# A change to a kernel

A Trainium2 kernel in raw Bass. Each change is traced through the code before it is run; then its result is given, and at the end why.

## The inputs

From the reference program:

~~~python
D_MODEL = 1024
BATCH = 1
SEQ = 512
DEPTH = 1
N_META = 16
D_SSD = D_MODEL
D_CONF = D_MODEL
D_MIX = D_SSD + D_CONF
SSD_HEADDIM = 64
SSD_HEADS = D_SSD // SSD_HEADDIM
SSD_GROUPS = 4
SSD_HPG = SSD_HEADS // SSD_GROUPS
SSD_STATE = 128
SSD_CONV = 4
SSD_CHUNK = 128
D_XBC = D_SSD + 2 * SSD_GROUPS * SSD_STATE
CONF_KERNEL = 31
D_IN = D_SSD + D_XBC + SSD_HEADS + 2 * D_CONF
PEER_HEADS = 8
PEER_NKEYS = 128
PEER_EXPERTS = PEER_NKEYS * PEER_NKEYS
PEER_DKEY = 256
PEER_TOPK = 16
PEER_BLOCK = 256
EPS = 1e-5
HEAD_DIM = 64
N_Q_HEADS = 8
N_KV_HEADS = 2
Q_REP = N_Q_HEADS // N_KV_HEADS
ATTN_WIDTH = N_Q_HEADS * HEAD_DIM
KV_WIDTH = N_KV_HEADS * HEAD_DIM
WINDOW = 128
ATTN_BLOCK = 128
N_GMLP_GROUPS = 8
GMLP_WIDTH = D_MODEL - ATTN_WIDTH
GMLP_GROUP_DIM = GMLP_WIDTH // N_GMLP_GROUPS
CHUNK = 128
MIX_WIDTH = ATTN_WIDTH + GMLP_WIDTH
IN_WIDTH = ATTN_WIDTH + 2 * KV_WIDTH + 2 * GMLP_WIDTH
N_EXPERTS = 32
TOP_K = 4
D_FF = D_MODEL
SWIGLU_LIMIT = 7.0
SWIGLU_ALPHA = 1.702
def setup_inputs(seed=0):
    out = dict(first_inputs(seed))
    for name, value in second_inputs(seed + 1).items():
        if name != "x":
            out[name + "_2"] = value
    return out
def setup_inputs(seed=0):
    import zlib
    import numpy as np
    out = dict(_drawn_inputs(seed))
    spreads = {}
    factors = {'ssd_conv_b': 2.778,
     'ssd_D': 10.657,
     'conf_conv_b': 3.146,
     'conf_ln_g': 2.779,
     'conf_ln_b': 5.152,
     'b_in_2': 3.62,
     'sinks_2': 49.815,
     'ln_v_g_2': 6.527,
     'ln_v_b_2': 24.121,
     'b_spatial_2': 4.153,
     'b_router_2': 4.347,
     'b_gate_2': 8.0,
     'b_up_2': 8.0,
     'b_down_2': 6.364,
     'ln2_b_2': 2.852,
     'ssd_norm_w': 2.751,
     'norm_ffn_w': 2.884,
     'b_out_2': 2.699}
    for name, (base, spread) in spreads.items():
        noise = np.random.default_rng([zlib.crc32(name.encode()), seed]).standard_normal(out[name].shape)
        drawn = base * np.exp(spread * noise) if base else spread * noise
        out[name] = __import__('jax').numpy.asarray(drawn.astype(out[name].dtype))
    for name, factor in factors.items():
        out[name] = (out[name] * factor).astype(out[name].dtype)
    return out
~~~

## The kernel

This version passes the check below. Parts that the changes do not touch are left out, as marked.

~~~python
from contextlib import ExitStack
import concourse.bass as bass
from concourse import mybir
F32 = mybir.dt.float32
F32R = mybir.dt.float32r
I32 = mybir.dt.int32
U32 = mybir.dt.uint32
ACT = mybir.ActivationFunctionType
ALU = mybir.AluOpType
AX = mybir.AxisListType
P = 128
D = 1024
KD = D // P
T = 512
M = T // P
META = 16
TA = T + META
# ... lines 18 to 20 left out
HEADS = 16
# ... lines 22 to 24 left out
CONV = 4
CK = 31
COL_XBC, COL_DT, COL_A, COL_G = 1024, 3072, 3088, 4112
PH = 8
TOPK = 16
NK = 128
ds = bass.ds
def chained(eng, sem, start=0):
# ... lines 33 to 38 left out
class Stage:
# ... lines 40 to 49 left out
    def sb(self, name, shape, dt=F32):
        return self.ctx.enter_context(self.nc.sbuf_tensor(f"{self.name}_{name}", shape, dt))
    def ps(self, name, shape, dt=F32):
        return self.ctx.enter_context(self.nc.psum_tensor(f"{self.name}_{name}", shape, dt))
    def sem(self, name):
        self.sems.append(self.nc.alloc_semaphore(f"{self.name}_{name}"))
        return self.sems[-1]
# ... lines 57 to 79 left out
def stage_norm_in(nc, c, a):
    with Stage(nc, "norm") as s:
# ... lines 82 to 90 left out
        chain, turned, copied = s.sem("chain"), s.sem("turned"), s.sem("copied")
# ... lines 92 to 145 left out
def stage_project(nc, c, a):
    w_in = rows(a["w_in"][0])
    with Stage(nc, "proj") as s:
# ... lines 149 to 155 left out
        sg = s.sb("sg", [P, 2, TA])
        pad = CK - 1 - META
        gated = s.sb("gated", [P, 2, pad + TA])
        raw = s.sb("raw", [P, 2, CONV - 1 + TA])
# ... lines 160 to 163 left out
        ps = s.ps("ps", [P, 8, 512])
# ... lines 165 to 168 left out
        sig, g_ready, chain = s.sem("sig"), s.sem("g_ready"), s.sem("chain")
# ... lines 170 to 175 left out
        with s.block() as block:
# ... lines 177 to 261 left out
            def _(dve):
# ... lines 263 to 270 left out
                bias = dtb[:].unsqueeze(1).to_broadcast([P, M, HEADS])
# ... lines 272 to 370 left out
def stage_ssd(nc, c, a):
    CH = M + 1
    with Stage(nc, "ssd") as s:
# ... lines 374 to 401 left out
        def cols(ch):
# ... lines 403 to 593 left out
def stage_out_proj(nc, c, a, name, yT, w_dram, kt, resid, resid_scale, bias=None):
    RING = 4
    with Stage(nc, name) as s:
# ... lines 597 to 601 left out
        res_in, bias_in, used, done, chain = (s.sem(n) for n in ("res_in", "bias_in", "used", "done", "chain"))
# ... lines 603 to 646 left out
def stage_token_norm(nc, c, a, name, dst, dstT=None, centre=False, norm=True, row_w=None, row_b=None, col_w=None,
                     save=None):
    src = c.h
    with Stage(nc, name) as s:
# ... lines 651 to 656 left out
        (w_in, summed, meaned, centred, squared, var, root, inv, scaled, turned, copied, saved, chain) = (
            s.sem(n) for n in ("w_in", "summed", "meaned", "centred", "squared", "var", "root", "inv", "scaled",
                               "turned", "copied", "saved", "chain"))
        n_w = 16 * sum(v is not None for v in (row_w, row_b, col_w))
        with s.block() as block:
            @block.sync
            def _(sp):
                if row_w is not None:
                    sp.dma_start(rw[:], row_w.to_broadcast([P, D])).then_inc(w_in, 16)
                if row_b is not None:
                    sp.dma_start(rb[:], row_b.to_broadcast([P, D])).then_inc(w_in, 16)
# ... lines 668 to 675 left out
            def _(act):
                if not norm:
                    return
                if centre:
                    for m in range(M):
                        act.activation(junk[:, m % 2, :], src[:, m, :], ACT.Copy, accum_out=stat[:, 0, m:m + 1]).then_inc(summed, 1)
# ... lines 682 to 691 left out
            def _(dve):
                step = chained(dve, chain)
                if norm:
                    if centre:
                        dve.wait_ge(summed, M)
                        step(dve.tensor_scalar(stat[:, 0, :], stat[:, 0, :], 1.0 / D, None, ALU.mult))
                        for m in range(M):
                            dve.tensor_scalar(dst[:, m, :], src[:, m, :], stat[:, 0, m:m + 1], None,
                                              ALU.subtract).then_inc(centred, 1)
                    dve.wait_ge(squared, M)
                    dve.tensor_scalar(stat[:, 1, :], stat[:, 1, :], 1.0 / D, EPS, ALU.mult, ALU.add).then_inc(var, 1)
# ... lines 703 to 719 left out
                for i in range(2 * M):
                    m, h = i // 2, i % 2
                    dve.wait_ge(turned, i + 1)
# ... lines 723 to 730 left out
            def _(pe):
                if dstT is None:
                    return
                for i in range(2 * M):
# ... lines 735 to 741 left out
                    t.then_inc(turned, 1)
def stage_peer_scores(nc, c, a):
    NQ = 2 * PH
    with Stage(nc, "score") as s:
# ... lines 746 to 755 left out
        hi = s.sb("hi", [P, PH, TOPK], U32)
        posf = s.sb("posf", [P, 2, PH, TOPK])
        gate = s.sb("gate", [P, PH, TOPK])
        total = s.sb("total", [P, PH])
        eq = s.sb("eq", [P, PH, TOPK, TOPK])
        pick = s.sb("pick", [P, 3, PH * TOPK])
# ... lines 762 to 765 left out
        (keys_in, q_done, q_taken, s_done, s_taken, s_used, chain, centred, exped, picks, turned, copied) = (
            s.sem(n) for n in ("keys_in", "q_done", "q_taken", "s_done", "s_taken", "s_used", "chain", "centred",
                               "exped", "picks", "turned", "copied"))
        wq = rows(a["peer_w_query"][0])
        LOW = -3.0e38
        with s.block() as block:
# ... lines 772 to 779 left out
            def _(pe):
# ... lines 781 to 802 left out
                for m in range(M):
# ... lines 804 to 808 left out
                    t.then_inc(turned, 1)
# ... lines 810 to 812 left out
            def _(act):
                for n in range(NQ):
                    act.wait_ge(q_done, n + 1)
                    act.activation(qT[:, n, :], q_ps[:, n % 2, :], ACT.Copy).then_inc(q_taken, 1)
                def take(m):
                    if m >= 2:
                        act.wait_ge(s_used, m - 1)
                    for b in range(4):
                        act.wait_ge(s_done, 4 * m + b + 1)
                        act.activation(S[:, m % 2, 4 * b:4 * b + 4, :], s_ps[:, b, :, :], ACT.Copy).then_inc(s_taken, 1)
                take(0)
                for m in range(M):
# ... lines 825 to 827 left out
                    act.activation(gate[:], gate[:], ACT.Exp).then_inc(exped, 1)
                    act.wait_ge(turned, m + 1)
                    act.activation(c.idxT[:, :, m * P:m * P + P], t_ps[:, 0:3, :], ACT.Copy).then_inc(copied, 1)
            @block.vector
            def _(dve):
# ... lines 833 to 847 left out
                for m in range(M):
# ... lines 849 to 857 left out
                    dve.tensor_tensor(gate[:], best[:], best[:, :, 0:1].to_broadcast([P, PH, TOPK]),
                                      ALU.subtract).then_inc(centred, 1)
# ... lines 860 to 864 left out
                    if m >= 1:
                        dve.wait_ge(turned, m)
# ... lines 867 to 882 left out
def stage_gate_matrix(nc, c, a):
    U = 4
    with Stage(nc, "gates") as s:
# ... lines 886 to 888 left out
        ps = s.ps("ps", [P, 2, U, NK])
# ... lines 890 to 892 left out
        with s.block() as block:
# ... lines 894 to 905 left out
            def _(pe):
                pe.sem_inc(g_done, 2)
# ... lines 908 to 915 left out
            def _(act):
                act.sem_inc(taken, 2)
                for b in range(BATCHES):
                    if b >= 2:
                        act.wait_ge(saved[b % 2], 16 * (b // 2))
                    with act.Fori(0, per) as q:
                        for u in range(2):
                            act.wait_ge(g_done, q * 2 + (2 * per * b + u + 3))
                            act.activation(out[:, b % 2, :, ds(q * (2 * U) + u * U, U)],
                                           ps[:, u, :, :].rearrange("p t i -> p i t"), ACT.Copy).then_inc(taken, 1)
# ... lines 926 to 932 left out
def stage_peer_experts(nc, c, a):
    G = 4
# ... lines 935 to 938 left out
    with Stage(nc, "experts") as s:
# ... lines 940 to 946 left out
        hid = s.sb("hid", [P, G, T])
        hid_hi = s.sb("hid_hi", [P, G, T], F32R)
        hid_lo = s.sb("hid_lo", [P, G, T], F32R)
# ... lines 950 to 956 left out
        with s.block() as block:
            @block.sync
            def _(sp):
                def load_wd(e0):
                    sp.dma_start(wd[:], wd_d[:, :, ds(e0, G * P)]).then_inc(wd_in, 16)
                def load_gt(k0):
                    sp.dma_start(gt[:].rearrange("p b (i t) -> p b i t", t=TB), g_d[:, :, ds(k0, G), :]).then_inc(gt_in, 16)
                def load_wu(k0):
                    sp.dma_start(wu[:], wu_d[:, ds(k0, G), :]).then_inc(wu_in, 16)
# ... lines 966 to 978 left out
            def _(pe):
                with pe.Fori(0, N) as it:
                    for j in range(G):
                        pe.wait_ge(wd_h, it * G + (j + 1))
                        pe.wait_ge(wd_l, it * G + (j + 1))
                        for k in range(KD):
                            hi, lo = tile(wd_hi, j)[:, k, :], tile(wd_lo, j)[:, k, :]
# ... lines 986 to 990 left out
                    for y in range(8):
# ... lines 992 to 994 left out
                        for j in range(G):
# ... lines 996 to 998 left out
                            hi, lo = hid_hi[:, j, m * P:m * P + P], hid_lo[:, j, m * P:m * P + P]
# ... lines 1000 to 1005 left out
            def _(act):
                def split_wd(nth, j):
                    act.wait_ge(wd_in, nth * 16 + 16)
                    act.activation(tile(wd_hi, j), tile(wd, j), ACT.Copy).then_inc(wd_h, 1)
                def group(it, last):
                    for j in range(G):
                        act.wait_ge(h_done, it * G + (j + 1))
                        act.activation(hid[:, j, :], H[:, j, :], ACT.Gelu).then_inc(gelued, 1)
                        act.wait_ge(wu_in, it * 16 + 16)
                        act.activation(wu_hi[:, j, :], wu[:, j, :], ACT.Copy).then_inc(wu_h, 1)
                        act.wait_ge(gated, it * G + (j + 1))
                        act.activation(hid_hi[:, j, :], hid[:, j, :], ACT.Copy).then_inc(hid_h, 1)
# ... lines 1018 to 1026 left out
            def _(dve):
                def split_wd(nth, j):
                    dve.wait_ge(wd_h, nth * G + (j + 1))
                    dve.tensor_tensor(tile(wd_lo, j), tile(wd, j), tile(wd_hi, j).bitcast(F32),
                                      ALU.subtract).then_inc(wd_l, 1)
                def group(it, last):
                    dve.wait_ge(gt_in, it * 16 + 16)
                    for j in range(G):
# ... lines 1035 to 1038 left out
                        dve.tensor_tensor(wu_lo[:, j, :], wu[:, j, :], wu_hi[:, j, :].bitcast(F32),
                                          ALU.subtract).then_inc(wu_l, 1)
                        dve.wait_ge(hid_h, it * G + (j + 1))
                        dve.tensor_tensor(hid_lo[:, j, :], hid[:, j, :], hid_hi[:, j, :].bitcast(F32),
                                          ALU.subtract).then_inc(hid_l, 1)
# ... lines 1044 to 1052 left out
                dve.sem_inc(added, 1)
# ... lines 1054 to 1058 left out
def stage_split_x(nc, c):
    with Stage(nc, "splitx") as s:
        high, low = s.sem("high"), s.sem("low")
        with s.block() as block:
            @block.scalar
            def _(act):
                for k in range(KD):
                    act.activation(c.x_hi[:, k, :], c.hT[:, k, :], ACT.Copy).then_inc(high, 1)
            @block.vector
            def _(dve):
                for k in range(KD):
                    dve.wait_ge(high, k + 1)
                    dve.tensor_tensor(c.x_lo[:, k, :], c.hT[:, k, :], c.x_hi[:, k, :].bitcast(F32),
                                      ALU.subtract).then_inc(low, 1)
AH = 8
AJ = 4
# ... lines 1075 to 1078 left out
EXPERTS = 32
EK = 4
BLOCKS = (T * EK) // P + EXPERTS - 1
NBLK = BLOCKS + 1
LIMIT, SWIGLU = 7.0, 1.702
ROWS = T * EK
def stage_project2(nc, c, a):
    w_d = rows(a["w_in_2"])
    with Stage(nc, "proj2") as s:
# ... lines 1088 to 1094 left out
        ps = s.ps("ps", [P, 8, 512])
# ... lines 1096 to 1100 left out
        with s.block() as block:
            @block.sync
            def _(sp):
                sp.dma_start(rb[:], a["b_in_2_row"].to_broadcast([P, P + 512])).then_inc(rb_in, 16)
                for i, (lo, hi) in enumerate(parts):
                    sp.dma_start(w[:, :, lo:hi], w_d[:, :, lo:hi]).then_inc(w_in[i], 16)
# ... lines 1107 to 1134 left out
            def _(act):
# ... lines 1136 to 1139 left out
                for i, (out, t) in enumerate(chans):
                    act.wait_ge(done, 5 + i + 1)
                    act.activation(out, ps[:, 5 + i % 3, :], ACT.Identity if i < 5 else ACT.Gelu_apprx_tanh,
                                   bias=cb[:, t:t + 1]).then_inc(taken, 1)
# ... lines 1144 to 1171 left out
def stage_attention(nc, c, a):
    W2 = 2 * P
    with Stage(nc, "attn") as s:
# ... lines 1175 to 1191 left out
        with s.block() as block:
# ... lines 1193 to 1212 left out
            def _(pe):
                def scores(i):
                    n, j = i // AJ, i % AJ
                    lo, width = span(n)
# ... lines 1217 to 1223 left out
                def turn(i):
# ... lines 1225 to 1232 left out
                    x.then_inc(turned, 1)
# ... lines 1234 to 1263 left out
            def _(act):
                def exps(i):
                    lo, width = span(i // AJ)
                    b = i % 2
                    act.wait_ge(maxed, i + 1)
                    for t in range(2):
                        act.activation(sc[:, b, t, lo:lo + width], sc[:, b, t, lo:lo + width], ACT.Exp,
                                       bias=top[:, b, t, 0:1], accum_out=top[:, b, t, 2:3])
                        ins = act.activation(top[:, b, t, 1:2], sink[:, t, i % AJ:i % AJ + 1], ACT.Exp, bias=top[:, b, t, 0:1])
                    ins.then_inc(exped, 1)
                def copies(i):
                    act.wait_ge(turned, i + 1)
                    if i >= 2:
                        act.wait_ge(o_done, i - 1)
                    if i < AJ:
                        act.activation(pT[:, i % 2, 1:4:2, :], X[:, i % 2, 1:4:2, :], ACT.Copy).then_inc(pt_ok, 1)
                    else:
                        act.activation(pT[:, i % 2, :, :], X[:, i % 2, :, :], ACT.Copy).then_inc(pt_ok, 1)
                def outs(i):
                    n, j = i // AJ, i % AJ
                    act.wait_ge(o_done, i + 1)
                    act.activation(c.mixT[:, j, n * P:n * P + P], O[:, i % 2, 0:P], ACT.Copy).then_inc(o_taken, 1)
# ... lines 1286 to 1295 left out
            def _(dve):
                step = chained(dve, chain)
                def maxes(i):
                    n, j, b = i // AJ, i % AJ, i % 2
                    lo, width = span(n)
                    dve.wait_ge(s_done, i + 1)
                    if i >= 2:
                        dve.wait_ge(turned, i - 1)
# ... lines 1304 to 1311 left out
                def norms(i):
                    b = i % 2
                    lo, width = span(i // AJ)
# ... lines 1315 to 1335 left out
def stage_route(nc, c, a):
    ME = [P, M, EXPERTS]
    with Stage(nc, "route") as s:
# ... lines 1339 to 1345 left out
        gate = s.sb("gate", [P, M, EK])
# ... lines 1347 to 1367 left out
        ps = s.ps("ps", [P, 8, 512])
# ... lines 1369 to 1374 left out
        with s.block() as block:
            @block.sync
            def _(sp):
                sp.dma_start(wr[:], rows(a["w_router_2"][0])).then_inc(wr_in, 16)
                sp.dma_start(br[:], a["b_router_2"].to_broadcast([P, EXPERTS])).then_inc(br_in, 16)
# ... lines 1380 to 1402 left out
            def _(pe):
# ... lines 1404 to 1420 left out
                t.then_inc(turned, 1)
# ... lines 1422 to 1430 left out
            def _(act):
                act.wait_ge(shifted, 1)
                act.activation(gate[:], gate[:], ACT.Exp).then_inc(exped, 1)
                act.wait_ge(turned, 1)
                act.activation(geT[:], ps[0:EXPERTS, 3, :].rearrange("e (m t) -> e m t", m=M), ACT.Copy).then_inc(gt_ok, 1)
            @block.vector
            def _(dve):
# ... lines 1438 to 1449 left out
                dve.tensor_tensor(gate[:], v8[:, :, 0:EK], v8[:, :, 0:1].to_broadcast([P, M, EK]),
                                  ALU.subtract).then_inc(shifted, 1)
# ... lines 1452 to 1462 left out
                step(dve.tensor_reduce(tot[:], gate[:], AX.X, ALU.add))
                step(dve.reciprocal(tot[:], tot[:]))
                step(dve.tensor_tensor(gate[:], gate[:], tot[:].unsqueeze(2).to_broadcast([P, M, EK]), ALU.mult))
                step(dve.tensor_tensor(hg[:], hot[:], gate[:].rearrange("p m k -> p (m k)").unsqueeze(2)
                                       .to_broadcast([P, M * EK, EXPERTS]), ALU.mult))
# ... lines 1468 to 1472 left out
                step(dve.tensor_copy(cnt[:], ps[:, 2, 0:EXPERTS]))
# ... lines 1474 to 1478 left out
                step(dve.tensor_tensor(start[:], end[:], nb[:], ALU.subtract))
                step(dve.tensor_scalar(rank[:], ps[:, 1, 0:M * EXPERTS].rearrange("p (m e) -> p m e", m=M), -1.0, None, ALU.add))
# ... lines 1481 to 1488 left out
                step(dve.tensor_tensor(hg[:].rearrange("p (m k) e -> p m k e", m=M), hot4,
                                       rank[:].unsqueeze(2).to_broadcast([P, M, EK, EXPERTS]), ALU.mult))
# ... lines 1491 to 1493 left out
                dve.tensor_copy(entry[:, :, 2], gate[:].rearrange("p m k -> p (m k)").bitcast(I32)).then_inc(dest_ok, 1)
                step(dve.tensor_tensor(ecmp[:], end[0:1, :].unsqueeze(1).to_broadcast([1, NBLK, EXPERTS]),
                                       c.count[0:1, 0:NBLK].unsqueeze(2).to_broadcast([1, NBLK, EXPERTS]), ALU.is_le))
                step(dve.tensor_reduce(ownf[:], ecmp[:], AX.X, ALU.add))
                step(dve.tensor_scalar(ownf[:], ownf[:], float(EXPERTS - 1), None, ALU.min))
                step(dve.tensor_copy(c.owner[0:1, 0:NBLK], ownf[:]))
                step(dve.tensor_copy(c.owner[0:1, NBLK:NBLK + 1], end[0:1, EXPERTS - 1:EXPERTS]))
                for i in range(2 * M):
                    m, n = i // 2, i % 2
                    dve.wait_ge(b_done, i + 1)
                    out = c.h[:, m, n * 512:n * 512 + 512]
                    dve.scalar_tensor_tensor(out=out, in0=out, scalar=ALPHA, in1=ps[:, 4 + i % 4, :],
                                             op0=ALU.mult, op1=ALU.add).then_inc(b_taken, 1)
def stage_experts(nc, c, a):
    CHUNK = 512
    HT = 4
# ... lines 1510 to 1543 stand in the diff
        def owner_of(eng, j):
            return eng.value_load(c.owner[0:1, ds(j, 1)], min_val=0, max_val=EXPERTS - 1)
        def chunk_of(it, u, q):
            i = CHUNKS * u + q
            return i % RAW, it * (2 * CHUNKS // RAW) + i // RAW
# ... lines 1549 to 1564 stand in the diff
                        j = it * 2 + u
# ... lines 1566 to 1578 stand in the diff
                n = n_blocks(pool)
                def gather(j, b):
                    pool.tensor_copy(slot[:, b, :], c.slots[:, ds(j, 1), :].rearrange("p o w -> p (o w)")).then_inc(slotted, 1)
                    pool.wait_ge(slotted, j + 1)
                    pool.sem_inc(paced, 1)
                    pool.indirect_dma_start(out=xg[:, b, :], out_offset=None, in_=c.h_rows[:, :],
                                            in_offset=bass.IndirectOffsetOnAxis(ap=slot[:, b, 0:1].bitcast(U32), axis=0),
                                            bounds_check=T - 1, oob_is_err=False).then_inc(gathered[b], 16)
                gather(0, 0)
                with pool.Fori(0, NBLK // 2) as it:
                    for u in range(2):
                        j = it * 2 + u
# ... lines 1591 to 1597 stand in the diff
                                                    in_=y[:, u, :], in_offset=None, bounds_check=ROWS - 1,
                                                    oob_is_err=False).then_inc(stored, 16)
                            pool.wait_ge(stored, j * 16 + 16)
            @block.tensor
            def _(pe):
                n = n_blocks(pe)
                def turn(b, nth):
                    pe.wait_ge(gathered[b], nth * 16 + 16)
                    for h in range(2):
# ... lines 1607 to 1647 stand in the diff
            def _(act):
                n = n_blocks(act)
                def high(it, u, p, first=False):
                    r, nth = chunk_of(it, u, p // 2)
                    if p % 2 == 0:
# ... lines 1653 to 1677 stand in the diff
                with act.Fori(0, NBLK // 2) as it:
# ... lines 1679 to 1693 stand in the diff
                                ins = act.activation(y[:, u, b * CHUNK:(b + 1) * CHUNK], Y[:, b, :], ACT.Copy,
                                                     scale=slot[:, u, 2:3].bitcast(F32))
                            ins.then_inc(y_ok, 1)
            @block.vector
            def _(dve):
                n = n_blocks(dve)
# ... lines 1700 to 1734 stand in the diff
                with dve.Fori(0, NBLK // 2) as it:
# ... lines 1736 to 1755 stand in the diff
        r = s.sb("r", [P, M, EK, D])
        loaded = [s.sem(f"loaded{m}") for m in range(M)]
        chain = s.sem("chain")
        src = c.pair_rows.rearrange("(m p k) d -> p m k d", p=P, k=EK)
        with s.block() as block:
            @block.sync
            def _(sp):
                for m in range(M):
                    sp.dma_start(r[:, m, :, :], src[:, m, :, :]).then_inc(loaded[m], 16)
# ... lines 1765 to 1771 left out
def program(nc, a, out):
    with ExitStack() as ctx:
# ... lines 1774 to 1783 left out
        with ExitStack() as peer:
            c.peer(peer)
            with ExitStack() as tmp:
                xn = c.sb(tmp, "xn", [P, M, D])
# ... lines 1788 to 1796 left out
def second_block(nc, c, a, out):
    with ExitStack() as mix:
        c.second(mix)
        stage_project2(nc, c, a)
        stage_attention(nc, c, a)
        stage_out_proj(nc, c, a, "out2", c.mixT, a["w_out_2"], KD, None, ALPHA, bias=a["b_out_2"])
# ... lines 1803 to 1809 left out
class Common:
    def __init__(self, nc, ctx):
        self.nc = nc
        self.ident = self.sb(ctx, "ident", [P, P])
# ... lines 1814 to 1817 left out
    def sb(self, ctx, name, shape, dt=F32):
        return ctx.enter_context(self.nc.sbuf_tensor(f"all_{name}", shape, dt))
# ... lines 1820 to 1826 left out
        self.x_hi = self.sb(ctx, "x_hi", [P, KD, T], F32R)
        self.x_lo = self.sb(ctx, "x_lo", [P, KD, T], F32R)
    def second(self, ctx):
# ... lines 1830 to 1835 left out
    def routed(self, ctx):
# ... lines 1837 to 1839 left out
        self.h_rows = self.nc.dram_tensor("h_rows", [T, D], F32, kind="Internal").ap()
        self.pair_rows = self.nc.dram_tensor("pair_rows", [ROWS, D], F32, kind="Internal").ap()
# ... lines 1842 to 1850 left out
def layout(inputs):
    import numpy as np
    v = {k: np.asarray(x) for k, x in inputs.items()}
    def channels(x):
        return np.ascontiguousarray(x.reshape(-1, P).T)
    def channel_rows(x):
        return np.ascontiguousarray(x.reshape(x.shape[0], -1, P).transpose(2, 1, 0))
# ... lines 1858 to 1862 left out
    out["ssd_D"] = channels(np.repeat(v["ssd_D"][0], 64))
    keys = np.stack([v["peer_sub_keys_1"][0], v["peer_sub_keys_2"][0]], 1)
    out["peer_keysT"] = np.ascontiguousarray(keys.reshape(2 * PH, NK, P).transpose(2, 0, 1))
    for k in ("w_out", "peer_w_query", "peer_w_up"):
        out[k] = v[k]
    out["peer_w_downT"] = np.ascontiguousarray(v["peer_w_down"][0].T)
    out["norm_ffn_w"] = channels(v["norm_ffn_w"][0])
    out["norm_final_w"] = v["norm_final_w"][None]
    heads = np.arange(AH * 64).reshape(2, AJ, 64).transpose(1, 0, 2).reshape(-1)
    cols = np.concatenate([heads, np.arange(AH * 64, 1792)])
    out["w_in_2"] = np.ascontiguousarray(v["w_in_2"][0][:, cols])
    out["b_in_2_col"] = channels(v["b_in_2"][0][cols])
    out["b_in_2_row"] = np.concatenate([v["b_in_2"][:, COL_V:COL_U], v["b_in_2"][:, COL_S:]], 1)
# ... lines 1876 to 1882 stand in the diff
    return out
def kernel(**inputs):
    from concourse import bacc
    from concourse.bass_utils import run_bass_kernel_spmd
    nc = bacc.Bacc("TRN2", target_bir_lowering=False, num_devices=1)
    arrays = {f"in_{k}": x for k, x in layout(inputs).items()}
    a = {k[3:]: nc.dram_tensor(k, x.shape, F32, kind="ExternalInput").ap() for k, x in arrays.items()}
    out = nc.dram_tensor("out", (1, T, D), F32, kind="ExternalOutput").ap()
# ... lines 1891 to 1893 left out
~~~

## The check

Each version is built for the chip and then run in the instruction-level simulator with its race detector on. The run must end, and the outputs must be finite and agree with the reference within bounds. A version can fail by a data race, a semaphore race, a deadlock, NaN or inf, wrong values, a read of memory that it has not written, or a refusal by the build. The simulator fills memory that was never written with NaN and refuses most reads of bytes that still belong to an earlier tile. The race detector takes semaphore waits and drains, with what follows from them, as order. Queue order serves between TensorE's matmuls and transposes, except in the row-tile case below; on another engine it does not order a compute instruction's write after an earlier compute instruction's read, whatever the distance. It also counts as data races, when nothing orders them, two engines on one PSUM bank and 32-partition quadrant, reads included; two matmuls from different row tiles of one tiling mode into one bank and quadrant; and two Pool instructions in which different Q7 cores both read or both write the same 16 partitions, the cores being counted from each operand's start partition. A wait on an engine's compute instruction covers its earlier compute instructions. Most reads of SBUF or PSUM bytes last written under another tensor's name are refused, padding included.

## Change 1, to the kernel above

~~~diff
--- before.py
+++ after.py
@@ -1510,34 +1510,34 @@
     CHUNKS, PIECES = 6, 12
     RAW, RING = 4, 4
     PIECE = KD * CHUNK // 2
+    STARTED = 2 * RAW
     with Stage(nc, "moe") as s:
         raw = [s.sb(f"raw{i}", [P, KD * CHUNK])[:] for i in range(RAW - 1)] + [c.hT[:].rearrange("p k t -> p (k t)")]
         w_hi = [s.sb(f"w_hi{i}", [P, PIECE], F32R) for i in range(RING)]
         w_lo = [s.sb(f"w_lo{i}", [P, PIECE], F32R) for i in range(RING)]
-        bias_all = s.sb("bias_all", [P, EXPERTS, 2 * KD])
-        bias = s.sb("bias", [P, 2, 2 * KD])
+        bias = s.sb("bias", [2 * EXPERTS, 2 * D], F32R)
+        pick = s.sb("pick", [2 * EXPERTS, P], F32R)
         slot = s.sb("slot", [P, 2, 4], I32)
         xg = s.sb("xg", [P, 2, D])
         x_hi = s.sb("x_hi", [P, KD, P], F32R)
         x_lo = s.sb("x_lo", [P, KD, P], F32R)
-        ga = s.sb("ga", [P, 2, HT, P])
-        up = s.sb("up", [P, 2, HT, P])
-        sg = s.sb("sg", [P, 2, HT, P])
-        hid = s.sb("hid", [P, HT, P])
+        ga = s.sb("ga", [P, CHUNK])
+        up = s.sb("up", [P, CHUNK])
+        sg = s.sb("sg", [P, CHUNK])
+        hid = s.sb("hid", [P, CHUNK])
         hid_hi = s.sb("hid_hi", [P, KD, P], F32R)
         hid_lo = s.sb("hid_lo", [P, KD, P], F32R)
         y = s.sb("y", [P, 2, D])
-        GU = s.ps("GU", [P, 4, HT, P])
+        GU = s.ps("GU", [P, 4, CHUNK])
         Y = s.ps("Y", [P, 2, CHUNK])
         X = s.ps("X", [P, 2, 4, P])
         raw_in = [s.sem(f"raw_in{i}") for i in range(RAW)]
-        raw_used = [s.sem(f"raw_used{i}") for i in range(RAW)]
         bias_in = s.sem("bias_in")
         gathered = [s.sem(f"gathered{i}") for i in range(2)]
-        (slotted, paced, biased, x_done, x_high, x_low, w_high, w_low, piece_done, g_ok, u_ok, sig, h_chain, h_ok,
-         h_high, h_low, y_ok, stored) = (s.sem(n) for n in (
-             "slotted", "paced", "biased", "x_done", "x_high", "x_low", "w_high", "w_low", "piece_done", "g_ok",
-             "u_ok", "sig", "h_chain", "h_ok", "h_high", "h_low", "y_ok", "stored"))
+        (slotted, paced, bias_high, bias_ok, picked, x_done, x_high, x_low, w_high, w_low, piece_done,
+         g_ok, sig, h_chain, h_ok, turned, h_high, h_low, y_ok, stored) = (s.sem(n) for n in (
+             "slotted", "paced", "bias_high", "bias_ok", "picked", "x_done", "x_high", "x_low", "w_high",
+             "w_low", "piece_done", "g_ok", "sig", "h_chain", "h_ok", "turned", "h_high", "h_low", "y_ok", "stored"))
         wg_d, wu_d, wd_d = (a[n][0] for n in ("w_gate_2", "w_up_2", "w_down_2"))
         def n_blocks(eng):
             return eng.value_load(c.owner[0:1, NBLK:NBLK + 1], min_val=1, max_val=BLOCKS)
@@ -1549,16 +1549,17 @@
         def cut(w, q):
             return w.rearrange("p (k n) -> p k n", n=CHUNK if q < 4 else D)
         def piece_of(r, p):
-            q, half = p // 2, p % 2
-            if q < 4:
-                return cut(raw[r], q)[:, :, half * 256:(half + 1) * 256]
-            return cut(raw[r], q)[:, 2 * half:2 * half + 2, :]
-        def split_of(w, p):
-            return w[p % RING][:].rearrange("p (k n) -> p k n", n=256 if p < 8 else D)
+            return raw[r][:, p % 2 * PIECE:(p % 2 + 1) * PIECE]
+        def h_turned(half):
+            return GU[:, 2 * half, :].rearrange("p (f t) -> p f t", f=HT)
+        def h_split(h, half):
+            return h[:, HT * half:HT * half + HT, :]
         with s.block() as block:
             @block.sync
             def _(sp):
-                sp.dma_start(bias_all[:], a["bias_gate_up"]).then_inc(bias_in, 16)
+                for part in range(2):
+                    sp.dma_start(y[EXPERTS * part:EXPERTS * part + EXPERTS, :, :],
+                                 a["bias_gate_up"]).then_inc(bias_in, 16)
                 n = n_blocks(sp)
                 with sp.Fori(0, NBLK // 2) as it:
                     for u in range(2):
@@ -1566,13 +1567,13 @@
                         with sp.If(j < n):
                             e = owner_of(sp, j)
                             for q in range(CHUNKS):
-                                r, nth = chunk_of(it, u, q)
+                                r, _ = chunk_of(it, u, q)
                                 if q < 4:
                                     w_d, half = (wg_d, wu_d)[q % 2], q // 2
                                     src = w_d[ds(e, 1), :, half * CHUNK:(half + 1) * CHUNK]
                                 else:
                                     src = wd_d[ds(e, 1), (q - 4) * CHUNK:(q - 3) * CHUNK, :]
-                                sp.wait_ge(raw_used[r], nth + 1)
+                                sp.wait_ge(w_low, j * PIECES + (STARTED + 2 * (q - RAW) + 2))
                                 sp.dma_start(cut(raw[r], q), src.rearrange("o (k p) n -> p (o k) n", p=P)).then_inc(raw_in[r], 16)
             @block.gpsimd
             def _(pool):
@@ -1591,7 +1592,7 @@
                         with pool.If(j + 1 < n):
                             gather(j + 1, 1 - u)
                         with pool.If(j < n):
-                            pool.wait_ge(y_ok, j + 2)
+                            pool.wait_ge(y_ok, j + 1)
                             pool.sem_inc(paced, 1)
                             pool.indirect_dma_start(out=c.pair_rows[:, :],
                                                     out_offset=bass.IndirectOffsetOnAxis(ap=slot[:, u, 1:2].bitcast(U32), axis=0),
@@ -1607,41 +1608,52 @@
                         for k in range(4):
                             t = pe.transpose(X[:, h, k, :], xg[:, b, (4 * h + k) * P:(4 * h + k + 1) * P], c.ident[:])
                     t.then_inc(x_done, 1)
-                for q in range(RAW):
-                    pe.sem_inc(raw_used[q], 1)
+                def turn_hidden(j, half):
+                    pe.wait_ge(h_ok, j * 2 + (half + 1))
+                    for f in range(HT):
+                        t = pe.transpose(h_turned(half)[:, f, :], hid[:, f * P:f * P + P], c.ident[:])
+                    t.then_inc(turned, 1)
                 turn(0, 0)
+                pe.wait_ge(bias_ok, 1)
                 with pe.Fori(0, NBLK // 2) as it:
                     for u in range(2):
                         j = it * 2 + u
                         with pe.If(j < n):
                             pe.wait_ge(x_low, j + 1)
+                            pe.wait_ge(picked, j + 1)
                             for p in range(PIECES):
                                 q, second = p // 2, p % 2
-                                hi, lo = split_of(w_hi, p), split_of(w_lo, p)
-                                pe.wait_ge(w_low, j * PIECES + (p + 1))
+                                hi, lo = cut(w_hi[p % RING][:], q), cut(w_lo[p % RING][:], q)
+                                if p == 8:
+                                    pe.wait_ge(y_ok, j + 1)
+                                    pe.wait_ge(h_low, j * 2 + 1)
+                                if p == 10:
+                                    pe.wait_ge(h_low, j * 2 + 2)
+                                pe.wait_ge(w_low, j * PIECES + (STARTED + p + 1))
                                 if q < 4:
+                                    out = GU[:, q, :]
                                     if not second:
-                                        pe.wait_ge((g_ok, u_ok)[q % 2], j * 2 + (q // 2 + 1))
+                                        o = D * (q % 2) + CHUNK * (q // 2)
+                                        pe.matmul(out, pick[:], bias[:, o:o + CHUNK], start=True, stop=False)
+                                    for k in range(4):
+                                        kx = 4 * second + k
+                                        pe.matmul(out, x_hi[:, kx, :], hi[:, k, :], start=False, stop=False)
+                                        pe.matmul(out, x_hi[:, kx, :], lo[:, k, :], start=False, stop=False)
+                                        mm = pe.matmul(out, x_lo[:, kx, :], hi[:, k, :], start=False, stop=(kx == KD - 1))
+                                else:
                                     for f in range(2):
-                                        out, cols = GU[:, q, 2 * second + f, :], slice(f * P, f * P + P)
-                                        for k in range(KD):
-                                            pe.matmul(out, hi[:, k, cols], x_hi[:, k, :], start=(k == 0), stop=False)
-                                            pe.matmul(out, hi[:, k, cols], x_lo[:, k, :], start=False, stop=False)
-                                            mm = pe.matmul(out, lo[:, k, cols], x_hi[:, k, :], start=False, stop=(k == KD - 1))
-                                else:
-                                    if p == 8:
-                                        pe.wait_ge(y_ok, j + 1)
-                                    if not second:
-                                        pe.wait_ge(h_low, j * 2 + (q - 3))
-                                    for b in range(2):
-                                        cols = slice(b * CHUNK, (b + 1) * CHUNK)
-                                        for f in range(2):
-                                            h = HT * (q - 4) + 2 * second + f
+                                        h = HT * (q - 4) + 2 * second + f
+                                        for b in range(2):
+                                            cols = slice(b * CHUNK, (b + 1) * CHUNK)
                                             pe.matmul(Y[:, b, :], hid_hi[:, h, :], hi[:, f, cols], start=(h == 0), stop=False)
                                             pe.matmul(Y[:, b, :], hid_hi[:, h, :], lo[:, f, cols], start=False, stop=False)
                                             mm = pe.matmul(Y[:, b, :], hid_lo[:, h, :], hi[:, f, cols], start=False, stop=(h == KD - 1))
                                 mm.then_inc(piece_done, 1)
-                                if p == 7:
+                                if p == 5:
+                                    turn_hidden(j, 0)
+                                if p == 8:
+                                    turn_hidden(j, 1)
+                                if p == 9:
                                     with pe.If(j + 1 < n):
                                         turn(1 - u, it + u)
             @block.scalar
@@ -1653,25 +1665,20 @@
                         act.wait_ge(raw_in[r], nth * 16 + 16)
                     if not first:
                         act.wait_ge(piece_done, it * (2 * PIECES) + (PIECES * u + p + 1 - RING))
-                    act.activation(split_of(w_hi, p), piece_of(r, p), ACT.Copy).then_inc(w_high, 1)
+                    act.activation(w_hi[p % RING][:], piece_of(r, p), ACT.Copy).then_inc(w_high, 1)
                 def x_part(nth):
                     act.wait_ge(x_done, nth + 1)
                     act.activation(x_hi[:, 0:4, :], X[:, 0, :, :], ACT.Copy)
                     act.activation(x_hi[:, 4:8, :], X[:, 1, :, :], ACT.Copy).then_inc(x_high, 1)
-                def gate_and_up(j, u, half):
-                    act.wait_ge(g_ok, j * 2 + (half + 3))
-                    act.activation(sg[:, half, :, :], ga[:, half, :, :], ACT.Sigmoid, scale=SWIGLU).then_inc(sig, 1)
-                    act.wait_ge(piece_done, j * PIECES + (4 * half + 4))
-                    act.wait_ge(biased, j + 1)
-                    for f in range(HT):
-                        o = KD + HT * half + f
-                        ins = act.activation(up[:, half, f, :], GU[:, 2 * half + 1, f, :], ACT.Identity, bias=bias[:, u, o:o + 1])
-                    ins.then_inc(u_ok, 1)
+                def sigmoid(j, half):
+                    act.wait_ge(g_ok, j * 2 + (half + 1))
+                    act.activation(sg[:], ga[:], ACT.Sigmoid, scale=SWIGLU).then_inc(sig, 1)
                 def hidden(j, half):
-                    act.wait_ge(h_ok, j * 2 + (half + 1))
-                    act.activation(hid_hi[:, HT * half:HT * half + HT, :], hid[:], ACT.Copy).then_inc(h_high, 1)
-                act.sem_inc(u_ok, 2)
+                    act.wait_ge(turned, j * 2 + (half + 1))
+                    act.activation(h_split(hid_hi, half), h_turned(half), ACT.Copy).then_inc(h_high, 1)
                 act.sem_inc(y_ok, 1)
+                act.wait_ge(bias_in, 32)
+                act.activation(bias[:].rearrange("e (g n) -> e g n", g=2), y[0:2 * EXPERTS, :, :], ACT.Copy).then_inc(bias_high, 1)
                 x_part(0)
                 for p in range(RING):
                     high(0, 0, p, first=True)
@@ -1679,15 +1686,21 @@
                     for u in range(2):
                         j = it * 2 + u
                         with act.If(j < n):
-                            for half in range(2):
-                                for p in range(4 + 4 * half, 7 + 4 * half):
-                                    high(it, u, p)
-                                gate_and_up(j, u, half)
-                                high(it, u, 7 + 4 * half)
-                                hidden(j, half)
+                            for p in (4, 5, 6):
+                                high(it, u, p)
+                            sigmoid(j, 0)
+                            high(it, u, 7)
+                            high(it, u, 8)
+                            hidden(j, 0)
+                            high(it, u, 9)
+                            high(it, u, 10)
+                            sigmoid(j, 1)
+                            high(it, u, 11)
+                            hidden(j, 1)
                             with act.If(j + 1 < n):
+                                high(it + u, 1 - u, 0)
                                 x_part(j + 1)
-                                for p in range(RING):
+                                for p in range(1, RING):
                                     high(it + u, 1 - u, p)
                             act.wait_ge(piece_done, j * PIECES + PIECES)
                             for b in range(2):
@@ -1700,35 +1713,38 @@
                 def low(it, u, p):
                     r, _ = chunk_of(it, u, p // 2)
                     dve.wait_ge(w_high, it * (2 * PIECES) + (PIECES * u + p + 1))
-                    ins = dve.tensor_tensor(split_of(w_lo, p), piece_of(r, p), split_of(w_hi, p).bitcast(F32), ALU.subtract)
-                    ins.then_inc(w_low, 1)
-                    if p % 2 == 1:
-                        dve.wait_ge(w_low, it * (2 * PIECES) + (PIECES * u + p + 1))
-                        dve.sem_inc(raw_used[r], 1)
+                    dve.tensor_tensor(w_lo[p % RING][:], piece_of(r, p), w_hi[p % RING][:].bitcast(F32),
+                                      ALU.subtract).then_inc(w_low, 1)
                 def x_part(nth):
                     dve.wait_ge(x_high, nth + 1)
                     dve.tensor_tensor(x_lo[:, 0:4, :], X[:, 0, :, :], x_hi[:, 0:4, :].bitcast(F32), ALU.subtract)
                     dve.tensor_tensor(x_lo[:, 4:8, :], X[:, 1, :, :], x_hi[:, 4:8, :].bitcast(F32), ALU.subtract).then_inc(x_low, 1)
-                def gate(j, u, half):
+                def pick_bias(j):
+                    e = owner_of(dve, j)
+                    E2 = 2 * EXPERTS
+                    dve.tensor_tensor(pick[:], c.ident[0:E2, ds(e, 1)].to_broadcast([E2, P]),
+                                      c.ident[0:E2, ds(e + EXPERTS, 1)].to_broadcast([E2, P]), ALU.add).then_inc(picked, 1)
+                def gate(j, half):
                     dve.wait_ge(piece_done, j * PIECES + (4 * half + 2))
-                    for f in range(HT):
-                        o = HT * half + f
-                        ins = dve.tensor_scalar(ga[:, half, f, :], GU[:, 2 * half, f, :], bias[:, u, o:o + 1], LIMIT, ALU.add, ALU.min)
-                    ins.then_inc(g_ok, 1)
+                    dve.tensor_scalar(ga[:], GU[:, 2 * half, :], LIMIT, None, ALU.min).then_inc(g_ok, 1)
                 def unit(j, half):
-                    dve.wait_ge(u_ok, j * 2 + (half + 3))
-                    dve.tensor_scalar(up[:, half, :, :], up[:, half, :, :], LIMIT, -LIMIT, ALU.min, ALU.max).then_inc(h_chain, 1)
+                    dve.wait_ge(piece_done, j * PIECES + (4 * half + 4))
+                    dve.tensor_scalar(up[:], GU[:, 2 * half + 1, :], LIMIT, -LIMIT, ALU.min, ALU.max).then_inc(h_chain, 1)
                     dve.wait_ge(sig, j * 2 + (half + 1))
-                    dve.tensor_tensor(ga[:, half, :, :], ga[:, half, :, :], sg[:, half, :, :], ALU.mult).then_inc(h_chain, 1)
+                    dve.tensor_tensor(ga[:], ga[:], sg[:], ALU.mult).then_inc(h_chain, 1)
                     dve.wait_ge(h_chain, j * 4 + (2 * half + 2))
-                    dve.scalar_tensor_tensor(out=hid[:], in0=up[:, half, :, :], scalar=1.0, in1=ga[:, half, :, :],
+                    dve.scalar_tensor_tensor(out=hid[:], in0=up[:], scalar=1.0, in1=ga[:],
                                              op0=ALU.add, op1=ALU.mult).then_inc(h_ok, 1)
                 def hidden(j, half):
                     dve.wait_ge(h_high, j * 2 + (half + 1))
-                    h = slice(HT * half, HT * half + HT)
-                    dve.tensor_tensor(hid_lo[:, h, :], hid[:], hid_hi[:, h, :].bitcast(F32), ALU.subtract).then_inc(h_low, 1)
-                dve.sem_inc(g_ok, 2)
-                dve.wait_ge(bias_in, 16)
+                    dve.tensor_tensor(h_split(hid_lo, half), h_turned(half), h_split(hid_hi, half).bitcast(F32),
+                                      ALU.subtract).then_inc(h_low, 1)
+                dve.sem_inc(w_low, STARTED)
+                dve.wait_ge(bias_high, 1)
+                lows = slice(EXPERTS, 2 * EXPERTS)
+                lo_rows = bias[lows, :].rearrange("e (g n) -> e g n", g=2)
+                dve.tensor_tensor(lo_rows, y[lows, :, :], lo_rows.bitcast(F32), ALU.subtract).then_inc(bias_ok, 1)
+                pick_bias(0)
                 x_part(0)
                 for p in range(RING):
                     low(0, 0, p)
@@ -1736,20 +1752,25 @@
                     for u in range(2):
                         j = it * 2 + u
                         with dve.If(j < n):
-                            e = owner_of(dve, j)
-                            dve.tensor_copy(bias[:, u, :], bias_all[:, ds(e, 1), :].rearrange("p o w -> p (o w)")).then_inc(biased, 1)
-                            dve.wait_ge(biased, j + 1)
-                            for half in range(2):
-                                low(it, u, 4 + 4 * half)
-                                low(it, u, 5 + 4 * half)
-                                gate(j, u, half)
-                                low(it, u, 6 + 4 * half)
-                                unit(j, half)
-                                low(it, u, 7 + 4 * half)
-                                hidden(j, half)
+                            low(it, u, 4)
+                            low(it, u, 5)
+                            gate(j, 0)
+                            low(it, u, 6)
+                            unit(j, 0)
+                            low(it, u, 7)
+                            low(it, u, 8)
+                            hidden(j, 0)
+                            low(it, u, 9)
+                            gate(j, 1)
+                            low(it, u, 10)
+                            unit(j, 1)
+                            low(it, u, 11)
+                            hidden(j, 1)
                             with dve.If(j + 1 < n):
+                                pick_bias(j + 1)
+                                low(it + u, 1 - u, 0)
                                 x_part(j + 1)
-                                for p in range(RING):
+                                for p in range(1, RING):
                                     low(it + u, 1 - u, p)
 def stage_combine(nc, c, a):
     with Stage(nc, "comb") as s:
@@ -1876,7 +1897,7 @@
     out["w_out_2"] = np.ascontiguousarray(v["w_out_2"][0][np.concatenate([heads, np.arange(AH * 64, D)])])
     out["w_spatial_2T"] = np.ascontiguousarray(v["w_spatial_2"][0].transpose(2, 0, 1))
     bias = np.stack([v["b_gate_2"][0], v["b_up_2"][0]], 1)
-    out["bias_gate_up"] = np.ascontiguousarray(bias.reshape(EXPERTS, 2 * KD, P).transpose(2, 0, 1))
+    out["bias_gate_up"] = np.ascontiguousarray(bias)
     for k in ("ln_v_g_2", "ln_v_b_2", "sinks_2", "b_spatial_2", "b_out_2", "ln1_g_2", "ln1_b_2", "w_router_2",
               "b_router_2", "w_gate_2", "w_up_2", "w_down_2", "b_down_2", "ln2_g_2", "ln2_b_2"):
         out[k] = v[k]
~~~

### Trace

1. Hunks in order.
- Buffers: `bias_all` is replaced by `bias` [64, 2048] F32R and `pick` [64, 128]. `ga`, `up` and `sg` lose their half axis. `GU` is seen as four banks of 512. `raw_used`, `biased` and `u_ok` go; `bias_high`, `bias_ok`, `picked` and `turned` come.
- Views: `piece_of` takes contiguous halves; `h_turned` reuses GU banks 0 and 2.
- SP: the bias is loaded twice into `y`; the raw gate becomes `w_low`.
- Pool: the `y_ok` wait goes from `j + 2` to `j + 1`.
- PE: matmul operands swap, a bias matmul is added, hidden transposes are added, `turn` moves to p 9.
- ACT and DVE: new order of work, bias split, `pick_bias`.
- Layout: `bias_gate_up` becomes [32, 2, 1024].

2. Space and PSUM. The change per partition is +8192 (`bias`) +512 (`pick`) -2048 -128 -3·2048 = +384 bytes. The full total cannot be formed, because the `Common` tensors are left out. PSUM is GU 4 + Y 2 + X 2 = 8 banks, as before.

3. Do the piece shapes agree? PIECE = 8·512/2 = 2048. For q < 4, `cut(..., q)` gives k = 4, n = 512, and `kx = 4 * second + k` covers 0..7. For q of 4 or 5 it gives k = 2, n = 1024, and `h = HT * (q - 4) + 2 * second + f` covers 0..7. Output is [128 tokens, 512], one bank. These agree.

4. Is the bias right? `y[EXPERTS * part:...]` puts the 32 rows at partitions 0 and 32. ACT waits `bias_in` 32, the full count of both DMAs, and rounds 64 rows into `bias`. DVE subtracts on partitions 32..63, both inputs starting in quadrant 1. `pick` sums identity columns e and e+32, so the K = 64 matmul adds the high and low rows. Offset `o` is 0, 1024, 512, 1536 for q 0..3, matching gate/up order. PE waits `bias_ok` before the loop.

5. Is `pick` rewritten too early? `pick_bias(j + 1)` follows `hidden(j, 1)`, which waits `h_high` 2j+2, hence `turned` 2j+2, issued on PE after piece 8. The last `pick` read is piece 6. Ordered.

6. Raw gate. SP waits 12j+8+2(q-4)+2 = 12j+2q+2. For j = 0, q 0..3 need 2..8, met by `dve.sem_inc(w_low, STARTED)`; q = 4 needs 10, so pieces 0 and 1 are split. For j = 1, q = 0 it needs 14, pieces 0..5, which frees chunk 2, the slot (6 mod 4 = 2) it fills. DVE's `w_low` increment follows its `w_high` wait, so ACT's read is covered too. PE's `STARTED + p + 1` carries the same shift.

7. GU reuse. Bank 0 is read by `gate(j, 0)`, then by the transposes' readers. PE writes transposes after `h_ok` 2j+1, and the next block's piece 0 comes after `h_low` 2j+1 at p 8. Bank 2 closes by `h_ok` 2j+2 and `h_low` 2j+2; banks 1 and 3 by `h_ok`. Four transposes into one bank accumulate nothing.

8. Single `ga`, `up`, `sg`, `hid`. `gate(j, 1)` overwrites `ga` after `hidden(j, 0)`, whose `h_high` follows `turned`, which follows `h_ok`, after DVE's last read of `ga` and `up`. ACT's second `sigmoid` follows its own `turned` wait, so `sg` is free. `hid` is free once `turned` arrived. In `unit`, `h_chain` 4j+2·half+2 orders the last read after both writes.

9. x buffers. ACT's `high` for next piece 0 waits `piece_done` 12j+9, past the last `x_hi`/`x_lo` read (piece 7), before `x_part(j + 1)`. DVE's `x_lo` write follows `x_high`. X itself is rewritten at p 9 after `x_low` j+1. Closed.

10. Deadlock walk, block 0. `turn_hidden(0, 0)` at p 5 needs `h_ok` 1: DVE needs piece_done 2 and 4, `sig` 1 and `low` 6, and ACT's `high` 6 needs piece_done 3. All come before it. At p 8, `h_low` 1 needs `high` 8 (piece_done 5) and `turned` 1. After p 8, `h_ok` 2 needs `high` 10 (piece_done 7) and `unit` 1 (piece_done 8). At p 10, `h_low` 2 needs `high` 11 (piece_done 8). The next block's piece 3 needs piece_done 12, which PE reaches from `w_low` of pieces 10 and 11, already split. No cycle.

11. Pool store. The question is which value of `y_ok` marks block j's `y`. ACT still executes `act.sem_inc(y_ok, 1)` at its start, then `ins.then_inc(y_ok, 1)` after each block's two copies. So the start value is 1, after block 0 it is 2, after block j it is j + 2. PE's `pe.wait_ge(y_ok, j + 1)` means "block j-1 is copied", which is why the initial 1 exists. Pool now waits `j + 1` as well.
- Block 0: Pool waits 1, met by the bare `sem_inc`, then issues the indirect DMA from `y[:, 0, :]`. Nothing else holds it: `gather(0, 0)` and `gather(1, 1)` only wait on `slotted`.
- Block 1: it waits 2, which shows only block 0's copy, while `y[:, 1, :]` is still due.
- Last block: the same, one short.

12. Does another wait order ACT's copy before that DMA? Pool waits `stored` after the DMA only, and `slotted` is its own. ACT's `y` writes follow `piece_done`, which comes from PE, which waits on `gathered`; `gathered[1]` was issued before the store, so it does not tie the store to ACT either. ACT's write to `y[:, 0, :]` and the DMA read of it have no order.

13. The new bias staging adds another conflict on the same bytes: SP's `dma_start(y[0:64...])` writes them, and before its first store Pool waits neither on `bias_in` nor on anything after it. So the first store also races with SP's DMA. As the Trainium skill says of DMAs, only the completion semaphore orders two of them. Moreover partitions 64..127 of `y` have not been written at that moment, so a premature read meets NaN or bytes of an earlier tensor.

14. Weaker order elsewhere: the `slot` rewrite for block j+2 used to be ordered behind ACT's `scale=slot[:, u, 2:3]` read through `y_ok` j+2. That is lost too.

15. Weighing. The matmul swap, bias split, ring counts and bank reuse all close. The fault is `pool.wait_ge(y_ok, j + 1)` against the retained initial increment: the store runs one block early, unordered with ACT's copy and SP's staging write, on every schedule. The forecast is a data race on `y` at the first store; a refused or NaN read of the unwritten half of `y` is the close second.

Verdict before the run: it fails with a data race (chance of passing: 3 in 100).

### Result

The version read memory that it had not written, or went out of bounds.

~~~text
RuntimeError: Attempt to read data for sbuf tensor moe_y (id: 180) accessed memory that's potentially conflicting with
  - experts_hid_hi (line 51, 
~~~

## Trying a fix

Step 11 found it, and step 13 foresaw the stale read. The message names `moe_y` (id 180); "line 51" belongs to its cut entry for `experts_hid_hi`, the earlier tensor on those bytes. Only `y_ok` at `j + 2`, past the kept initial increment, marks block j's copies.

~~~diff
--- before.py
+++ after.py
@@ -1593,5 +1593,5 @@
                             gather(j + 1, 1 - u)
                         with pool.If(j < n):
-                            pool.wait_ge(y_ok, j + 1)
+                            pool.wait_ge(y_ok, j + 2)
                             pool.sem_inc(paced, 1)
                             pool.indirect_dma_start(out=c.pair_rows[:, :],
~~~

After `j + 2`, the store of block j follows both ACT copies into `y[:, u, :]`. These follow `piece_done`, hence `bias_ok` and both staging loads. The `slot` rewrite is ordered again. ACT reaches the count without waiting for that store, so no cycle appears, and no space is added. What remains is a fault that the early stop hid, in the operand swap, the bias split or the hidden transposes; their counts recount cleanly, so passing is likely. Chance of passing: 90 in 100.

The patched version passed the check.

The run confirms that waiting for `j + 2` suffices in the simulator; the patched version was not run on a chip. The patch cures the fault and gives up only the lowered Pool wait; the rest of the change stays. By the code, dropping `act.sem_inc(y_ok, 1)`, keeping Pool's `j + 1` and lowering PE's `y_ok` wait at `p == 8` to `j` would also mend it.

## Why change 1 failed

The rule that decides the case is that a wait on a semaphore with a starting increment must count that increment too. It comes from ACT's own lines: one bare increment, then one per block. Before the change, Pool's target was one above PE's, and that extra count protected the store and the `slot` rewrite.

A chip would be harmed (not run): by the code, nothing makes the store wait for its block's rows, and nothing stores them again, so stale rows can reach `pair_rows`. The Trainium skill's page on DMA says any semaphore wait happens on the issuing sequencer before dispatch, so this wait was the guard.

The trace in hindsight. Steps 11 to 13 reach the cause. Step 15 goes wrong in the ranking: it puts "a data race on `y` at the first store" first and "a refused or NaN read of the unwritten half of `y`" second. It assumed that the missing order would be reported before the read itself was refused.

The check's text says "Most reads of SBUF or PSUM bytes last written under another tensor's name are refused", and step 13 had already found that nothing had written partitions 64 to 127. The bare increment comes at ACT's start, while the copy waits for all twelve pieces of block 0, so the early read is practically sure to meet foreign bytes.

The race between the store and the staging DMA (step 13) and the lost order on `slot` (step 14) are real in the failing code. Waiting for `j + 2` closes both in the patched version. The recounts of +384 bytes, `w_low` 14 and `piece_done` 12j+9 hold.

To carry over. When a wait on a semaphore with a starting increment is lowered, count which producer step each value marks. If the early read would reach bytes never written under that name, expect the checker to refuse that read even though the missing order is also a race.
